# A change to a kernel

A Trainium2 kernel in raw Bass. Each change is traced through the code before it is run; then its result is given, and at the end why.

## The inputs

From the reference program:

~~~python
D_MODEL = 2048
BATCH = 1
SEQ = 512
DEPTH = 1
MLSTM_HEADS = 4
MLSTM_HEAD_DIM = 256
D_MLSTM = MLSTM_HEADS * MLSTM_HEAD_DIM
CHUNK = 128
FOURIER_GROUPS = 4
FOURIER_GROUP_DIM = 256
D_FOURIER = FOURIER_GROUPS * FOURIER_GROUP_DIM
N_BRANCHES = 2
N_EXPERTS = 16
CAPACITY_FACTOR = 2
D_EXPERT = 1024
EPS = 1e-6
N_GATE_COLS = 4 * MLSTM_HEADS
N_IN = 4 * D_MLSTM + D_FOURIER + N_GATE_COLS + N_BRANCHES * D_MODEL
kernel_name = "hybrid_mlstm_fnet_ec_moe_encoder"
_drawn_inputs = setup_inputs
def setup_inputs(seed: int = 0) -> dict:
    key = jax.random.key(seed)
    ks = jax.random.split(key, 16)
    f32 = jnp.float32
    nrm = lambda k, shape, fan_in: jax.random.normal(k, shape, f32) * (fan_in ** -0.5)
    x = jax.random.normal(ks[0], (BATCH, SEQ, D_MODEL), f32)
    norm1_g = 1.0 + 0.02 * jax.random.normal(ks[1], (DEPTH, D_MODEL), f32)
    w_in = nrm(ks[2], (DEPTH, D_MODEL, N_IN), D_MODEL)
    b_i = 0.1 * jax.random.normal(ks[3], (DEPTH, 2, MLSTM_HEADS), f32)
    b_f = 3.0 + 3.0 * jax.random.uniform(ks[4], (DEPTH, 2, MLSTM_HEADS), f32)
    b_if = jnp.stack([b_i[:, 0], b_f[:, 0], b_i[:, 1], b_f[:, 1]], axis=1)
    mh_g = 1.0 + 0.02 * jax.random.normal(ks[5], (DEPTH, D_MLSTM), f32)
    w_a = nrm(ks[6], (DEPTH, D_MLSTM, D_MODEL), D_MLSTM)
    w_b = nrm(ks[7], (DEPTH, D_FOURIER, D_MODEL), D_FOURIER)
    w_out = nrm(ks[8], (DEPTH, D_MODEL, D_MODEL), D_MODEL)
    norm2_g = 1.0 + 0.02 * jax.random.normal(ks[9], (DEPTH, D_MODEL), f32)
    w_router = nrm(ks[10], (DEPTH, D_MODEL, N_EXPERTS), D_MODEL)
    w1 = nrm(ks[11], (DEPTH, N_EXPERTS, D_MODEL, D_EXPERT), D_MODEL)
    w3 = nrm(ks[12], (DEPTH, N_EXPERTS, D_MODEL, D_EXPERT), D_MODEL)
    w2 = nrm(ks[13], (DEPTH, N_EXPERTS, D_EXPERT, D_MODEL), D_EXPERT)
    final_g = 1.0 + 0.02 * jax.random.normal(ks[14], (D_MODEL,), f32)
    return {"x": x, "norm1_g": norm1_g, "w_in": w_in, "b_if": b_if, "mh_g": mh_g,
            "w_a": w_a, "w_b": w_b, "w_out": w_out, "norm2_g": norm2_g,
            "w_router": w_router, "w1": w1, "w3": w3, "w2": w2, "final_g": final_g}
def setup_inputs(seed=0):
    import zlib
    import numpy as np
    out = dict(_drawn_inputs(seed))
    spreads = {}
    factors = {'mh_g': 7.095, 'norm2_g': 4.323, 'final_g': 2.786}
    for name, (base, spread) in spreads.items():
        noise = np.random.default_rng([zlib.crc32(name.encode()), seed]).standard_normal(out[name].shape)
        drawn = base * np.exp(spread * noise) if base else spread * noise
        out[name] = __import__('jax').numpy.asarray(drawn.astype(out[name].dtype))
    for name, factor in factors.items():
        out[name] = (out[name] * factor).astype(out[name].dtype)
    return out
~~~

## The kernel

This version passes the check below. Parts that the changes do not touch are left out, as marked.

~~~python
from contextlib import ExitStack
import numpy as np
import concourse.bass as bass
from concourse import mybir
ACT = mybir.ActivationFunctionType
ALU = mybir.AluOpType
F32 = mybir.dt.float32
F32R = mybir.dt.float32r
BF16 = mybir.dt.bfloat16
AXX = mybir.AxisListType.X
ds = bass.ds
P = 128
SEQ, D = 512, 2048
NT, KD = SEQ // P, D // P
H, DH = 4, 256
DM = H * DH
KM = DM // P
N_GATE = 4 * H
E, CAP, FE = 16, 64, 1024
KF = FE // P
EPS = 1e-6
NB = 512
COL_Q, COL_K, COL_V, COL_O, COL_U = (DM * i for i in range(5))
COL_IF = 5 * DM
COL_GA = COL_IF + N_GATE
COL_GB = COL_GA + D
MASKED = -1e30
DENSE_RING, DENSE_AHEAD = 4, 3
C_ID, C_IOTA, C_PAIR, C_SELI, C_SELF, C_MASK, C_SELROW = 0, 128, 256, 320, 384, 448, 1472
C_END = C_SELROW + 8 * P
def shape_constants():
# ... lines 32 to 43 left out
    c[:, C_MASK:C_MASK + NB] = np.tile(later, (1, NT))
    c[:, C_MASK + NB:C_MASK + 2 * NB] = np.tile(later.T, (1, NT))
# ... lines 46 to 50 left out
def build(nc, x, norm1_g, w_in, b_if, mh_g, w_a, w_b, w_out, norm2_g, w_router, w1, w3, w2, final_g,
# ... lines 52 to 54 left out
    KB = 1024
    BASE = 16512
    def sb(name, kb, shape, dt=F32):
        return nc.alloc_sbuf_tensor_at(name, shape, dt, offset=BASE + int(kb * KB))
    def sem(name):
        return ctx.enter_context(nc.semaphore(name))
# ... lines 61 to 66 left out
    xh = sb("xh", 44, [P, KD, NB], F32R)
    xl = sb("xl", 76, [P, KD, NB], F32R)
# ... lines 69 to 73 left out
    wif_h = sb("wif_h", 136, [P, KD, N_GATE], F32R)
    wif_l = sb("wif_l", 137, [P, KD, N_GATE], F32R)
# ... lines 76 to 79 left out
    uf = sb("uf", 172, [P, KM, NB])
    q_t = sb("q_t", 108, [P, 4, NB])
    k_t = sb("k_t", 116, [P, 4, NB])
    o_t = sb("o_t", 124, [P, 4, NB])
    v_aug = sb("v_aug", 132, [P, NT, 2, DH + 1])
    prob = sb("prob", 140.5, [P, 2, 10, P])
    hcomb = sb("hcomb", 150.5, [P, NT, DH])
    wgt = sb("wgt", 154.5, [P, 2, 2, NB])
    neg_m = sb("neg_m", 204, [64, NB])
    diag = sb("diag", 164.5, [P, 2, NB])
    a_col = sb("a_col", 9.75, [P, NT, 64])
    em_col = sb("em_col", 206, [P, NT, 64])
    sel_pair = sb("sel_pair", 162.5, [64, 4, P])
    r_g16 = sb("r_g16", 140.5, [N_GATE, NB])
    r_ones = sb("r_ones", 142.5, [64, NB])
    r_1 = sb("r_1", 144.5, [64, NB])
    r_2 = sb("r_2", 146.5, [64, NB])
    r_b = sb("r_b", 148.5, [64, NB])
    r_m = sb("r_m", 150.5, [64, NB])
    r_a = sb("r_a", 152.5, [64, NB])
    hm = sb("hm", 188, [P, KM, NB])
    merged = sb("merged", 108, [P, KD, NB])
    bh = sb("bh", 140, [P, KM, NB], F32R)
# ... lines 103 to 137 left out
    ps = ctx.enter_context(nc.psum_tensor("ps", [P, 8, NB], F32))
# ... lines 139 to 144 left out
    bif_col = small[0:N_GATE, 24:25]
# ... lines 146 to 154 left out
    def row_chunk(w, k, col, g):
        width = (w.shape[1] - col) // NB * NB
        block = w[k * P:(k + 2) * P, col:col + width].rearrange("(k p) (g n) -> p g k n", p=P, n=NB)
        return block[:, ds(g, 1)].rearrange("p g k n -> p (g k) n")
    A_N, C_N, D_N, E_N = 12, 32, 12, 16
    A_IT, C_IT, D_IT, E_IT = 2, 2, 4, 2
    A0 = 0
    C0 = A0 + A_N * A_IT
# ... lines 163 to 165 left out
    DENSE = E0 + E_N * E_IT
# ... lines 167 to 170 left out
    hi_ready, lo_ready, chunk_used = sem("hi_ready"), sem("lo_ready"), sem("chunk_used")
    neg_half_set = sem("neg_half_set")
    ss1_ready, rs1_mid, rs1_ready = sem("ss1_ready"), sem("rs1_mid"), sem("rs1_ready")
    x_scaled, xt_mm, xh_ready, xl_ready = sem("x_scaled"), sem("xt_mm"), sem("xh_ready"), sem("xl_ready")
    dft_hi_ready, dft_lo_ready = sem("dft_hi_ready"), sem("dft_lo_ready")
    uh_ready, ul_ready = sem("uh_ready"), sem("ul_ready")
    v_mm, vh_ready, vl_ready = sem("v_mm"), sem("vh_ready"), sem("vl_ready")
    uf_act, uf_dve = sem("uf_act"), sem("uf_dve")
    gates_mm, g16_ready, gsel_mm = sem("gates_mm"), sem("g16_ready"), sem("gsel_mm")
    rows_dve, rows_act, rows_t = sem("rows_dve"), sem("rows_act"), sem("rows_t")
    cols_ready, wif_hi_ready, wif_lo_ready = sem("cols_ready"), sem("wif_hi_ready"), sem("wif_lo_ready")
    mh_scaled = sem("mh_scaled")
    kq_act, kq_dve, v_act, v_dve, o_tanh = (sem("kq_act"), sem("kq_dve"), sem("v_act"), sem("v_dve"),
                                             sem("o_tanh"))
    sel_ready, ones_ready = sem("sel_ready"), sem("ones_ready")
    bc_mm, diag_ready, wgt_ready, sc_mm, p_ready = (sem("bc_mm"), sem("diag_ready"), sem("wgt_ready"),
                                                    sem("sc_mm"), sem("p_ready"))
    pv_mm, pv_out, c_chain = sem("pv_mm"), sem("pv_out"), sem("c_chain")
    ssh_ready, rsh_mid, rsh_ready, hn_ready, hn_t, hm_out, hm_ready = (
        sem("ssh_ready"), sem("rsh_mid"), sem("rsh_ready"), sem("hn_ready"), sem("hn_t"), sem("hm_out"), sem("hm_ready"))
    bh_ready, bl_ready = sem("bh_ready"), sem("bl_ready")
# ... lines 192 to 208 left out
    onehot_ready, gather_mm, xgh_ready, xgl_ready = (sem("onehot_ready"), sem("gather_mm"), sem("xgh_ready"),
                                                     sem("xgl_ready"))
# ... lines 211 to 221 left out
    E_CH = 24
    RING, E_HI = len(eraw), 3
    @block.sync
    def _(sp):
        def load(n0, per, i, j, src, slots=1):
            n = n0 + j
            if n >= 4 and slots:
                sp.wait_ge(chunk_used, i * per + (n - 4 + slots))
            sp.dma_start(raw[:, n % 4], src).then_inc(raw_in[n % 4], 16)
        sp.dma_start(cst[:, 0:C_MASK], consts[:, 0:C_MASK]).then_inc(ident_in, 16)
# ... lines 232 to 254 left out
        with sp.Fori(1, E_IT + 1) as turn:
            i = turn - 1
            for g in range(2):
                for j in range(8):
                    load(E0, E_N, i, 8 * g + j, row_chunk(w_out, 2 * j, 0, i * 2 + g))
        def load_expert(n, c, used=True):
            if used:
                sp.wait_ge(echunk_used, n * E_CH + (c - RING + 1))
# ... lines 263 to 272 left out
        for c in range(E_CH):
            if c == 0:
                sp.wait_ge(merged_ready, 2 * D_IT)
            if c == 4:
                sp.wait_ge(chunk_used, DENSE)
            load_expert(0, c, used=c >= RING)
        with sp.Fori(2, E + 1) as turn:
# ... lines 280 to 286 left out
    def _(act):
        copy = ACT.Copy
        def split_hi(n0, per, i, j):
            n = n0 + j
            act.wait_ge(raw_in[n % DENSE_RING], i * (per // DENSE_RING * 16) + 16 * (n // DENSE_RING + 1))
            if n >= DENSE_RING:
                act.wait_ge(chunk_used, i * per + (n - DENSE_RING + 1))
            act.activation(hi[:, n % DENSE_RING], raw[:, n % DENSE_RING], copy).then_inc(hi_ready, 1)
        for t in range(NT):
            act.dma_start(xin[:, t], x[t * P:(t + 1) * P, :]).then_inc(x_in[t], 16)
        act.dma_start(g1_col, norm1_g.rearrange("o (k p) -> p (o k)", p=P)).then_inc(vectors_in, 16)
        act.dma_start(g2_col, norm2_g.rearrange("o (k p) -> p (o k)", p=P)).then_inc(vectors_in, 16)
        act.dma_start(mh_col, mh_g.rearrange("o (k p) -> p (o k)", p=P)).then_inc(vectors_in, 16)
        act.dma_start(bif_col, b_if.rearrange("o a (h c) -> (o a h) c", c=1)).then_inc(vectors_in, 16)
        act.dma_start(wif[:], w_in[:, COL_IF:COL_IF + N_GATE].rearrange("(k p) n -> p k n", p=P)).then_inc(vectors_in, 16)
        act.dma_start(dft_raw[:], dft_channel.rearrange("(k p) n -> p k n", p=P)).then_inc(dft_in, 16)
        for t in range(NT):
# ... lines 304 to 308 left out
        for k in range(KD):
            act.wait_ge(xt_mm, k + 1)
            act.activation(xh[:, k], ps[:, k % 8], copy, scale=g1_col[:, k:k + 1]).then_inc(xh_ready, 1)
            if k >= KD - DENSE_AHEAD - 1 and k < KD - 1:
                split_hi(A0, 0, 0, k - (KD - DENSE_AHEAD - 1))
        act.wait_ge(dft_in, 16)
        act.wait_ge(ss1_ready, NT)
        act.activation(dft_hi[:], dft_raw[:], copy).then_inc(dft_hi_ready, 1)
        act.activation(wif_h[:], wif[:], copy).then_inc(wif_hi_ready, 1)
        for i in range(A_IT):
            for j in range(A_N):
                split_hi(A0 + i * A_N, 0, 0, j + DENSE_AHEAD)
                if i == 1 and j == 1:
                    act.wait_ge(gates_mm, 1)
                    act.activation(r_g16[:], ps[0:N_GATE, 4], ACT.Identity, bias=bif_col).then_inc(g16_ready, 1)
                if i == 1 and j == 3:
                    act.wait_ge(gsel_mm, 1)
                    act.activation(r_1[:], ps[0:64, 6], ACT.Abs).then_inc(rows_act, 1)
                    act.wait_ge(rows_act, 1)
                    act.activation(r_2[:], r_1[:], ACT.Exp, scale=-1.0).then_inc(rows_act, 1)
                    act.wait_ge(rows_act, 2)
                    act.activation(r_1[:], r_2[:], ACT.Ln, bias=1.0).then_inc(rows_act, 1)
                if i == 1 and j == 6:
                    act.wait_ge(rows_t, 1)
                    act.activation(a_col[:], ps[:, 7, 0:256].rearrange("p (t c) -> p t c", t=NT),
                                   copy).then_inc(cols_ready, 1)
                    act.activation(em_col[:], ps[:, 7, 256:512].rearrange("p (t c) -> p t c", t=NT), ACT.Exp,
                                   scale=-1.0).then_inc(cols_ready, 1)
                if j == 7:
                    act.wait_ge(chunk_used, A0 + i * A_N + 8)
                    for m in range(4):
                        act.activation(uh[:, m], ps[:, m], copy).then_inc(uh_ready, 1)
                    for b in range(8):
                        act.wait_ge(v_mm, 8 * i + b + 1)
                        act.activation(vh[:, b % 4, b // 4], ps[:, (4 + b) % 8], copy).then_inc(vh_ready, 1)
                if j == 11:
                    act.wait_ge(chunk_used, A0 + (i + 1) * A_N)
                    for m in range(2):
                        act.activation(uf[:, 4 * i + m], ps[:, 4 + m], copy).then_inc(uf_act, 1)
        def decay_weights(i, hh, ss):
            act.wait_ge(diag_ready, i * 4 + (2 * hh + 2))
            for s in ss:
                if s >= 2:
                    act.wait_ge(p_ready, i * 16 + (8 * hh + 2 * s - 2))
                elif hh:
                    act.wait_ge(p_ready, i * 16 + 8)
                for d in range(2):
                    bias = a_col[:, s, ds(i * 2 + (hh + 32 * d), 1)]
                    act.activation(wgt[:, d, s % 2, s * P:(s + 1) * P], diag[:, d, s * P:(s + 1) * P],
                                   ACT.Exp, bias=bias).then_inc(wgt_ready, 1)
                    rest = slice((s + 1) * P, NB) if d == 0 else slice(0, s * P)
                    if rest.stop > rest.start:
                        act.activation(wgt[:, d, s % 2, rest], ps[:, d, rest],
                                       ACT.Exp, bias=bias).then_inc(wgt_ready, 1)
        def head_squares(i, hh, ts):
            for t in ts:
                act.wait_ge(pv_out, i * 8 + (4 * hh + t + 1))
                if t or hh:
                    act.wait_ge(ssh_ready, i * 8 + (4 * hh + t))
                act.activation(junk_h[:], hcomb[:, t], ACT.Square, scale=DH ** -0.5,
                               accum_out=ssh[:, t:t + 1]).then_inc(ssh_ready, 1)
        with act.Fori(0, C_IT) as i:
            for j in range(C_N):
                split_hi(C0, C_N, i, j + DENSE_AHEAD)
                if j == 7:
                    act.wait_ge(chunk_used, i * C_N + (C0 + 8))
                    for m in range(2):
                        act.activation(k_t[:, m], ps[:, 4 + m], copy).then_inc(kq_act, 1)
                if j == 15:
                    act.wait_ge(chunk_used, i * C_N + (C0 + 16))
                    for m in range(2):
                        act.activation(q_t[:, m], ps[:, m], copy).then_inc(kq_act, 1)
                if j in (17, 18):
                    decay_weights(i, 0, (0, 1) if j == 17 else (2, 3))
                if j == 23:
                    act.wait_ge(chunk_used, i * C_N + (C0 + 24))
                    for t in range(2):
                        act.activation(v_aug[:, t, :, 0:DH], ps[:, 4 + t].rearrange("p (h d) -> p h d", h=2),
                                       copy).then_inc(v_act, 1)
                if j in (24, 25):
                    head_squares(i, 0, (0, 1) if j == 24 else (2, 3))
# ... lines 390 to 393 left out
                if j == 31:
                    act.wait_ge(chunk_used, i * C_N + (C0 + 32))
                    for m in range(4):
                        act.activation(o_t[:, m], ps[:, 4 + m], ACT.Tanh, scale=0.5).then_inc(o_tanh, 1)
        for half, base in ((0, D0), (1, D2)):
            src = hm if half else uf
            if half:
                act.wait_ge(chunk_used, D2)
            else:
                act.wait_ge(mh_scaled, 1)
                act.wait_ge(hm_ready, 4 * C_IT)
                act.wait_ge(hn_t, 2 * C_IT)
            for k in range(KM):
                act.activation(bh[:, k], src[:, k], copy,
                               scale=mh_col[:, k:k + 1] if half else 0.5).then_inc(bh_ready, 1)
            if not half:
                act.wait_ge(bl_ready, KM)
            def gated_group(i, first=False, last=False):
                for j in range(D_N):
                    split_hi(base, D_N, i, j + DENSE_AHEAD)
                    if j == 7:
                        act.wait_ge(chunk_used, i * D_N + (base + 8))
                        if not first:
                            act.wait_ge(merged_ready, i + D_IT * half)
                        for m in range(4):
                            act.activation(sig[:, m], ps[:, m], ACT.Tanh, scale=0.5).then_inc(sig_tanh, 1)
                    if j >= 8 and last:
                        for k in range(3 * (j - 8), 3 * (j - 7)):
                            act.activation(xh[:, k], merged[:, k], copy).then_inc(mh_ready, 1)
            if half == 0:
                gated_group(0, first=True)
# ... lines 425 to 437 left out
        def squares(g):
            act.wait_ge(x2_ready, 4 * g + 4)
            for t in range(NT):
                n = 4 * g + t
                if n:
                    act.wait_ge(sq2_ready, n)
                act.activation(junk_f[:], x2[:, t, g * NB:(g + 1) * NB], ACT.Square,
                               accum_out=ss2_parts[:, n:n + 1]).then_inc(sq2_ready, 1)
        def transposed_act(g):
            for c in range(2):
                act.wait_ge(x2t_mm, 4 * g + c + 1)
                act.activation(x2t[:, 4 * g + c], ps[:, 4 * (g % 2) + c], copy).then_inc(x2t_act, 1)
# ... lines 450 to 472 left out
        def split_ehi(n, c, first=False):
            act.wait_ge(eraw_in[c % RING], n * (E_CH // RING * 16) + 16 * (c // RING + 1))
            if not first:
                act.wait_ge(echunk_used, n * E_CH + (c - E_HI + 1))
            act.activation(ehi[:, c % E_HI], eraw[c % RING][:], copy).then_inc(ehi_ready, 1)
        def gathered_hi(n, half):
            act.wait_ge(gather_mm, 2 * n + (half + 1))
            act.activation(xg[:, 8 * half:8 * half + 8, 0:CAP], ps[:, half].rearrange("p (k n) -> p k n", k=8),
                           copy).then_inc(xgh_ready, 1)
        def onehot_bf16(n):
            act.wait_ge(onehot_ready, n + 1)
            act.activation(onehot_b[:], onehot[:, :, 0:CAP], copy).then_inc(onehot_b_ready, 1)
# ... lines 485 to 592 left out
    def _(dve):
        def split_lo(n0, per, i, j):
            n = n0 + j
            dve.wait_ge(hi_ready, i * per + (n + 1))
            at = n % DENSE_RING
            dve.tensor_tensor(lo[:, at], raw[:, at], hi[:, at].bitcast(F32),
                              ALU.subtract).then_inc(lo_ready, 1)
        for t in range(NT):
            dve.wait_ge(rs1_ready, t + 1)
            dve.tensor_scalar(xin[:, t], xin[:, t], rs1[:, t:t + 1], None, ALU.mult).then_inc(x_scaled, 1)
        for k in range(KD):
            dve.wait_ge(xh_ready, k + 1)
            dve.scalar_tensor_tensor(xl[:, k], ps[:, k % 8], g1_col[:, k:k + 1], xh[:, k].bitcast(F32),
                                     ALU.mult, ALU.subtract).then_inc(xl_ready, 1)
            if k >= KD - DENSE_AHEAD - 1 and k < KD - 1:
                split_lo(A0, 0, 0, k - (KD - DENSE_AHEAD - 1))
        dve.wait_ge(dft_hi_ready, 1)
        dve.tensor_tensor(dft_lo[:], dft_raw[:], dft_hi[:].bitcast(F32), ALU.subtract).then_inc(dft_lo_ready, 1)
        dve.wait_ge(wif_hi_ready, 1)
        dve.tensor_tensor(wif_l[:], wif[:], wif_h[:].bitcast(F32), ALU.subtract).then_inc(wif_lo_ready, 1)
        dve.tensor_scalar(mh_col, mh_col, 0.25, None, ALU.mult).then_inc(mh_scaled, 1)
        def log_gates():
            dve.wait_ge(gates_mm, 1)
            dve.memset(r_ones[:], 1.0).then_inc(rows_dve, 1)
            dve.memset(r_b[:], 0.0).then_inc(rows_dve, 1)
            dve.wait_ge(gsel_mm, 1)
            dve.wait_ge(rows_act, 3)
            dve.scalar_tensor_tensor(r_2[:], ps[0:64, 6], 0.0, r_1[:], ALU.min, ALU.subtract).then_inc(rows_dve, 1)
            dve.wait_ge(rows_dve, 3)
            dve.tensor_tensor_scan(r_b[0:4], r_ones[0:4], r_2[0:4], 0.0, ALU.mult, ALU.add).then_inc(rows_dve, 1)
            dve.tensor_tensor_scan(r_b[32:36, ::-1], r_ones[32:36, ::-1], r_2[32:36, ::-1], 0.0,
                                   ALU.mult, ALU.add).then_inc(rows_dve, 1)
            dve.wait_ge(rows_dve, 5)
            dve.tensor_tensor(r_a[:], ps[0:64, 5], r_b[:], ALU.subtract).then_inc(rows_dve, 1)
            dve.memset(r_m[:], 0.0).then_inc(rows_dve, 1)
            dve.wait_ge(rows_dve, 7)
# ... lines 629 to 631 left out
            dve.wait_ge(rows_dve, 9)
            dve.tensor_scalar(neg_m[:], r_m[:], -1.0, None, ALU.mult).then_inc(rows_dve, 1)
            dve.tensor_tensor(r_b[:], r_b[:], r_m[:], ALU.add).then_inc(rows_dve, 1)
        for i in range(A_IT):
            for j in range(A_N):
# ... lines 637 to 639 left out
                if j == 7:
                    for m in range(4):
                        dve.wait_ge(uh_ready, 4 * i + m + 1)
                        dve.tensor_tensor(ul[:, m], ps[:, m], uh[:, m].bitcast(F32),
                                          ALU.subtract).then_inc(ul_ready, 1)
                    for b in range(8):
                        dve.wait_ge(vh_ready, 8 * i + b + 1)
                        dve.tensor_tensor(vl[:, b % 4, b // 4], ps[:, (4 + b) % 8],
                                          vh[:, b % 4, b // 4].bitcast(F32), ALU.subtract).then_inc(vl_ready, 1)
                if j == 11:
                    dve.wait_ge(chunk_used, A0 + (i + 1) * A_N)
                    for m in range(2, 4):
                        dve.tensor_copy(uf[:, 4 * i + m], ps[:, 4 + m]).then_inc(uf_dve, 1)
        dve.wait_ge(tables_in, 16)
        def mask_diagonal(i, hh):
            for d in range(2):
                dve.wait_ge(bc_mm, i * 4 + (2 * hh + d + 1))
                dve.tensor_tensor(diag[:, d], ps[:, d], cst[:, C_MASK + d * NB:C_MASK + (d + 1) * NB],
                                  ALU.add).then_inc(diag_ready, 1)
        def probabilities(i, hh, ss):
            for s in ss:
                w_seen = (3, 7, 11, 14)[s]
                dve.wait_ge(sc_mm, i * 8 + (4 * hh + s + 1))
# ... lines 663 to 693 left out
        def head_norm(i, hh):
            dve.wait_ge(rsh_ready, i * 2 + (hh + 1))
            for t in range(NT):
                dve.tensor_scalar(hcomb[:, t], hcomb[:, t], rsh[:, t:t + 1], None, ALU.mult).then_inc(hn_ready, 1)
            dve.wait_ge(hn_t, i * 2 + (hh + 1))
            for c in range(2):
                dve.tensor_copy(hm[:, ds(i * 4 + (2 * hh + c), 1)].rearrange("p a b -> p (a b)"),
                                ps[:, c]).then_inc(hm_out, 1)
        with dve.Fori(0, C_IT) as i:
            for j in range(C_N):
                split_lo(C0, C_N, i, j + DENSE_AHEAD)
                if j == 7:
                    dve.wait_ge(chunk_used, i * C_N + (C0 + 8))
                    for m in range(2, 4):
                        dve.tensor_copy(k_t[:, m], ps[:, 4 + m]).then_inc(kq_dve, 1)
                    dve.tensor_copy(sel_pair[:].rearrange("p a b -> p (a b)"),
                                    cst[0:64, ds(i * 4 * P + C_SELROW, 4 * P)]).then_inc(sel_ready, 1)
                if j == 15:
                    dve.wait_ge(chunk_used, i * C_N + (C0 + 16))
                    for m in range(2, 4):
                        dve.tensor_copy(q_t[:, m], ps[:, m]).then_inc(kq_dve, 1)
# ... lines 715 to 717 left out
                if j == 23:
                    dve.wait_ge(chunk_used, i * C_N + (C0 + 24))
                    for t in range(2, 4):
                        dve.tensor_copy(v_aug[:, t, :, 0:DH],
# ... lines 722 to 741 left out
        def merged_lo(ks):
            for k in ks:
                dve.wait_ge(mh_ready, k + 1)
                dve.tensor_tensor(xl[:, k], merged[:, k], xh[:, k].bitcast(F32), ALU.subtract).then_inc(ml_ready, 1)
# ... lines 746 to 778 left out
        def add_out(g):
            dve.wait_ge(chunk_used, E0 + 8 * (g + 1))
            if g == 0:
                dve.wait_ge(x2_in, 16 * NT)
            for t in range(NT):
                dst = x2[:, t, g * NB:(g + 1) * NB]
                dve.tensor_tensor(dst, dst, ps[:, 4 * (g % 2) + t], ALU.add).then_inc(x2_ready, 1)
        def transposed_dve(g):
            for c in range(2, 4):
                dve.wait_ge(x2t_mm, 4 * g + c + 1)
                dve.tensor_copy(x2t[:, 4 * g + c], ps[:, 4 * (g % 2) + c]).then_inc(x2t_dve, 1)
        def add_logits(g):
            dve.wait_ge(logit_mm, g + 1)
            part = ps[:, 4 * (g % 2), 0:NT * E].rearrange("p (t e) -> p t e", t=NT)
            if g == 0:
                dve.tensor_copy(logit[:], part).then_inc(logit_added, 1)
            else:
                dve.wait_ge(logit_added, g)
                dve.tensor_tensor(logit[:], logit[:], part, ALU.add).then_inc(logit_added, 1)
# ... lines 798 to 818 left out
        def normed(t):
            dve.scalar_tensor_tensor(h2[:, t], x2[:, t], stat[:, 4 + t:5 + t], gain[:], ALU.mult,
                                     ALU.mult).then_inc(h2_ready, 1)
# ... lines 822 to 856 left out
        def rest(t):
            dve.wait_ge(part2_ready, t + 1)
            dve.tensor_tensor(h2_rest[:, t], h2[:, t], h2_parts[:, t, 1], ALU.subtract).then_inc(rest_ready, 1)
        dve.wait_ge(slot_mm, 1)
        dve.tensor_copy(slot[:, :, 0:E], ps[:, 6, 0:NT * E].rearrange("p (t e) -> p t e", t=NT)).then_inc(slot_ready, 1)
        def split_elo(n, c):
            dve.wait_ge(ehi_ready, n * E_CH + (c + 1))
            dve.tensor_tensor(elo[c % RING][:], eraw[c % RING][:], ehi[:, c % E_HI].bitcast(F32),
                              ALU.subtract).then_inc(elo_ready, 1)
        def gathered_lo(n, half):
            dve.wait_ge(xgh_ready, 2 * n + (half + 1))
            dve.tensor_tensor(xg[:, 8 * half:8 * half + 8, CAP:2 * CAP],
                              ps[:, half].rearrange("p (k n) -> p k n", k=8),
                              xg[:, 8 * half:8 * half + 8, 0:CAP].bitcast(F32),
                              ALU.subtract).then_inc(xgl_ready, 1)
        def build_onehot(n):
            dve.tensor_tensor(onehot[:], cst[:, C_IOTA:C_IOTA + P].unsqueeze(1).to_broadcast([P, NT, P]),
                              slot[:, :, ds(n, 1)].to_broadcast([P, NT, P]), ALU.is_equal).then_inc(onehot_ready, 1)
        def gate_out(n):
            dve.wait_ge(gate_g_mm, n + 1)
            dve.tensor_copy(gate[:], ps[:, 2, 0:1]).then_inc(gate_ready, 1)
# ... lines 878 to 886 left out
        def expert(n, last):
            for c in range(E_CH):
# ... lines 889 to 897 left out
                if c == 15:
# ... lines 899 to 903 left out
                    dve.tensor_tensor(hx[:, :, CAP:2 * CAP], h_f[:].rearrange("p (k n) -> p k n", k=KF),
                                      hx[:, :, 0:CAP].bitcast(F32), ALU.subtract).then_inc(hl_ready, 1)
                if c == 19:
                    gathered_lo(n + 1, 0)
                if c == 22:
                    gathered_lo(n + 1, 1)
                if c == 23:
                    for b in range(4):
                        dve.wait_ge(yh_ready, n * 4 + (b + 5))
                        dve.scalar_tensor_tensor(yl[:, b * NB:(b + 1) * NB], ps[:, 4 + b], gate[:, 0:1],
                                                 yh[:, b * NB:(b + 1) * NB].bitcast(F32), ALU.mult,
                                                 ALU.subtract).then_inc(yl_ready, 1)
                    dve.wait_ge(yl_ready, n * 4 + 8)
                    gate_out(n + 1)
# ... lines 918 to 921 left out
        def final_norm(t):
            dve.wait_ge(fg_in, 16)
            dve.wait_ge(rs3_ready, t + 1)
            dve.scalar_tensor_tensor(x2[:, t], x2[:, t], stat[:, 4 + t:5 + t], fgain[:], ALU.mult,
                                     ALU.mult).then_inc(fin_ready, 1)
# ... lines 927 to 937 left out
    def _(pe):
        def three(dst, wh, wl, mh, ml, first, last):
            pe.matmul(dst, wh, mh, start=first, stop=False)
            pe.matmul(dst, wh, ml, start=False, stop=False)
            return pe.matmul(dst, wl, mh, start=False, stop=last)
        def weights_stationary(n0, per, i, j, mh, ml, bank0, k0, k_total):
            n = n0 + j
            pe.wait_ge(lo_ready, i * per + (n + 1))
            for kk in range(2):
                k = k0 + kk
                for m in range(4):
                    cols = slice(m * P, (m + 1) * P)
                    ins = three(ps[:, bank0 + m], hi[:, n % DENSE_RING, kk, cols], lo[:, n % DENSE_RING, kk, cols],
                                mh[:, k], ml[:, k], k == 0, k == k_total - 1)
            ins.then_inc(chunk_used, 1)
        def tokens_stationary(n0, per, i, j, bank0, k0, k_total):
            n = n0 + j
            pe.wait_ge(lo_ready, i * per + (n + 1))
            for kk in range(2):
                k = k0 + kk
                for t in range(NT):
                    tok = slice(t * P, (t + 1) * P)
                    ins = three(ps[:, bank0 + t], xh[:, k, tok], xl[:, k, tok], hi[:, n % DENSE_RING, kk], lo[:, n % DENSE_RING, kk],
                                k == 0, k == k_total - 1)
            ins.then_inc(chunk_used, 1)
        pe.wait_ge(ident_in, 16)
        for t in range(NT):
# ... lines 965 to 972 left out
                ins = pe.transpose(ps[:, k % 8, t * P:(t + 1) * P], xin[:, t, k * P:(k + 1) * P], ident)
            ins.then_inc(xt_mm, 1)
        pe.wait_ge(xl_ready, 12)
        for i in range(A_IT):
            base = A0 + i * A_N
            for j in range(8):
                if i == 0:
                    pe.wait_ge(xl_ready, min(2 * j + 2, KD))
                weights_stationary(base, 0, 0, j, xh, xl, 0, 2 * j, KD)
                if i == 1 and j == 0:
                    pe.wait_ge(uf_act, 2)
                    pe.wait_ge(wif_lo_ready, 1)
                    for k in range(KD):
                        ins = three(ps[0:N_GATE, 4], wif_h[:, k], wif_l[:, k], xh[:, k], xl[:, k], k == 0, k == KD - 1)
                    ins.then_inc(gates_mm, 1)
                if i == 1 and j == 2:
                    pe.wait_ge(g16_ready, 1)
                    pe.wait_ge(uf_act, 2)
                    pe.wait_ge(uf_dve, 2)
                    pe.matmul(ps[0:64, 5], cst[0:N_GATE, C_SELI:C_SELI + 64], r_g16[:], start=True, stop=True)
                    pe.matmul(ps[0:64, 6], cst[0:N_GATE, C_SELF:C_SELF + 64], r_g16[:], start=True,
                              stop=True).then_inc(gsel_mm, 1)
                if i == 1 and j == 5:
                    pe.wait_ge(rows_dve, 11)
                    for r, row in enumerate((r_a, r_b)):
                        for t in range(NT):
                            at = r * 256 + t * 64
                            ins = pe.transpose(ps[:, 7, at:at + 64], row[:, t * P:(t + 1) * P], ident[0:64, 0:64])
                    ins.then_inc(rows_t, 1)
            if i == 1:
                pe.wait_ge(cols_ready, 2)
            if i == 0:
                pe.wait_ge(dft_lo_ready, 1)
            else:
                pe.wait_ge(uf_act, 2 * i)
                pe.wait_ge(uf_dve, 2 * i)
            pe.wait_ge(ul_ready, 4 * i + 4)
            for b in range(8):
                g, t = b // 4, b % 4
                tok = slice(t * P, (t + 1) * P)
                for k in range(2):
                    ins = three(ps[:, (4 + b) % 8], uh[:, 2 * g + k, tok], ul[:, 2 * g + k, tok],
                                dft_hi[:, k], dft_lo[:, k], k == 0, k == 1)
                ins.then_inc(v_mm, 1)
            pe.wait_ge(vl_ready, 8 * i + 8)
            for t in range(NT):
                n = base + 8 + t
                pe.wait_ge(lo_ready, n + 1)
                for m in range(4):
                    for cs in range(2):
                        c0 = cs * DH + (m % 2) * P
                        ins = three(ps[:, 4 + m], vh[:, t, m // 2, c0:c0 + P], vl[:, t, m // 2, c0:c0 + P],
                                    hi[:, n % DENSE_RING, cs], lo[:, n % DENSE_RING, cs], t == 0 and cs == 0, t == NT - 1 and cs == 1)
                ins.then_inc(chunk_used, 1)
        def decay_rows(i, hh):
            for d in range(2):
                pe.matmul(ps[:, d], sel_pair[:, 2 * hh + d], neg_m[:], start=True, stop=True).then_inc(bc_mm, 1)
        def scores(i, hh, ss):
            for s in ss:
                if s >= 2:
                    pe.wait_ge(p_ready, i * 16 + (8 * hh + 2 * s - 2))
                elif hh:
                    pe.wait_ge(pv_out, i * 8 + 4)
                for c in range(2):
                    ins = pe.matmul(ps[:, 2 + s % 2], k_t[:, 2 * hh + c, s * P:(s + 1) * P],
                                    q_t[:, 2 * hh + c], start=c == 0, stop=c == 1)
                ins.then_inc(sc_mm, 1)
# ... lines 1040 to 1052 left out
        def head_transpose(i, hh):
            pe.wait_ge(hn_ready, i * 8 + (4 * hh + 4))
            for t in range(NT):
                for c in range(2):
                    ins = pe.transpose(ps[:, c, t * P:(t + 1) * P], hcomb[:, t, c * P:(c + 1) * P], ident)
            ins.then_inc(hn_t, 1)
        pe.wait_ge(uf_act, 2 * A_IT)
        pe.wait_ge(uf_dve, 2 * A_IT)
        pe.wait_ge(ones_ready, 1)
        with pe.Fori(0, C_IT) as i:
            for j in range(8):
                weights_stationary(C0, C_N, i, j, xh, xl, 4, 2 * j, KD)
            for j in range(8):
                weights_stationary(C0, C_N, i, 8 + j, xh, xl, 0, 2 * j, KD)
            pe.wait_ge(kq_act, i * 4 + 2)
            pe.wait_ge(kq_dve, i * 4 + 2)
            for j in range(8):
                tokens_stationary(C0, C_N, i, 16 + j, 4, 2 * j, KD)
                if j == 1:
# ... lines 1072 to 1098 left out
            def gated_group(i, first):
                for j in range(8):
                    weights_stationary(base, D_N, i, j, xh, xl, 0, 2 * j, KD)
                pe.wait_ge(bl_ready, KM * (half + 1))
                if not first:
                    pe.wait_ge(merged_ready, i + D_IT * half)
                for j in range(4):
                    weights_stationary(base, D_N, i, 8 + j, bh, bl, 4, 2 * j, KM)
                pe.wait_ge(sig_tanh, i * 4 + (4 * D_IT * half + 4))
# ... lines 1108 to 1111 left out
        def transpose_x2(g):
            pe.wait_ge(x2_ready, 4 * g + 4)
            for c in range(4):
                for t in range(NT):
                    at = (4 * g + c) * P
                    ins = pe.transpose(ps[:, 4 * (g % 2) + c, t * P:(t + 1) * P], x2[:, t, at:at + P], ident)
                ins.then_inc(x2t_mm, 1)
        def logits(g):
            pe.wait_ge(x2t_act, 2 * g + 2)
            pe.wait_ge(x2t_dve, 2 * g + 2)
            if g == 0:
                pe.wait_ge(wg_ready, 1)
            for t in range(NT):
                for c in range(4):
                    k = 4 * g + c
                    ins = pe.matmul(ps[:, 4 * (g % 2), t * E:(t + 1) * E], x2t[:, k, t * P:(t + 1) * P], wif[:, k],
                                    start=c == 0, stop=c == 3)
            ins.then_inc(logit_mm, 1)
# ... lines 1130 to 1152 left out
        def gather(ks, done):
            for k in ks:
                dst, cols = ps[:, k // 8, (k % 8) * CAP:(k % 8 + 1) * CAP], slice(k * P, (k + 1) * P)
                for t in range(NT):
                    pe.matmul(dst, h2_parts[:, t, 0, cols], onehot_b[:, t], start=t == 0, stop=False)
                    pe.matmul(dst, h2_parts[:, t, 1, cols], onehot_b[:, t], start=False, stop=False)
                    ins = pe.matmul(dst, h2_rest[:, t, cols], onehot_b[:, t], start=False, stop=t == NT - 1)
            if done:
                ins.then_inc(gather_mm, 1)
        def gather_gate(g):
            for t in range(NT):
                ins = pe.matmul(ps[:, 2, 0:1], onehot[:, t], aff[:, t, ds(g, 1)], start=t == 0, stop=t == NT - 1)
            ins.then_inc(gate_g_mm, 1)
        def scatter(blk):
            t, b = blk // 4, blk % 4
            tok, cols = slice(t * P, (t + 1) * P), slice(b * NB, (b + 1) * NB)
            pe.matmul(ps[:, 4 + b], onehot_t[:, tok], yh[:, cols], start=True, stop=False)
            pe.matmul(ps[:, 4 + b], onehot_t[:, tok], yl[:, cols], start=False, stop=True).then_inc(sc_out_mm, 1)
        pe.wait_ge(onehot_b_ready, 1)
        pe.wait_ge(rest_ready, 2)
        pe.wait_ge(rest_p_ready, 2)
        gather(range(0, 8), True)
        gather(range(8, 16), True)
        gather_gate(0)
        with pe.Fori(0, E) as n:
            pe.wait_ge(xgl_ready, n * 2 + 2)
            for c in range(E_CH):
                if c == 8:
                    pe.wait_ge(gate_ready, n + 1)
                if c == 16:
                    pe.wait_ge(hl_ready, n + 1)
                    pe.wait_ge(scat_out, n * 16 + 16)
                pe.wait_ge(elo_ready, n * E_CH + (c + 1))
                if c < 16:
                    for kk in range(2):
                        k = 2 * (c % 8) + kk
                        for half in range(2):
# ... lines 1190 to 1246 left out
_INS = ["x", "norm1_g", "w_in", "b_if", "mh_g", "w_a", "w_b", "w_out", "norm2_g", "w_router", "w1", "w3", "w2",
        "final_g"]
def kernel(**inputs):
    import concourse.bacc as bacc
    from concourse.bass_utils import run_bass_kernel_spmd
    nc = bacc.Bacc("TRN2", target_bir_lowering=False, num_devices=1)
    arrays = {f"in_{n}": np.ascontiguousarray(inputs[n]) for n in _INS}
    arrays["in_consts"], arrays["in_dft_channel"], arrays["in_dft_token"] = shape_constants()
    views = {n: nc.dram_tensor(n, a.shape, mybir.dt.from_np(a.dtype), kind="ExternalInput").ap()
             for n, a in arrays.items()}
    out = nc.dram_tensor("out", (1, SEQ, D), F32, kind="ExternalOutput").ap()
    make(nc, views, out)
    return run_bass_kernel_spmd(nc, [arrays], core_ids=[0]).results[0]["out"]
def make(nc, v, out):
    build(nc, v["in_x"].rearrange("b s d -> (b s) d"), v["in_norm1_g"],
          v["in_w_in"].rearrange("l d n -> (l d) n"), v["in_b_if"], v["in_mh_g"],
          v["in_w_a"].rearrange("l d n -> (l d) n"), v["in_w_b"].rearrange("l d n -> (l d) n"),
          v["in_w_out"].rearrange("l d n -> (l d) n"), v["in_norm2_g"],
          v["in_w_router"].rearrange("l d n -> (l d) n"),
          v["in_w1"].rearrange("l e d n -> (l e) d n"), v["in_w3"].rearrange("l e d n -> (l e) d n"),
          v["in_w2"].rearrange("l e d n -> (l e) d n"), v["in_final_g"], v["in_consts"], v["in_dft_channel"],
          v["in_dft_token"], out.rearrange("b s d -> (b s) d"))
~~~

## The check

Each version is built for the chip and then run in the instruction-level simulator with its race detector on. The run must end, and the outputs must be finite and agree with the reference within bounds. A version can fail by a data race, a semaphore race, a deadlock, NaN or inf, wrong values, a read of memory that it has not written, or a refusal by the build. The simulator fills memory that was never written with NaN and refuses most reads of bytes that still belong to an earlier tile.

## Change 1, to the kernel above

~~~diff
--- before.py
+++ after.py
@@ -86,11 +86,13 @@
     hcomb = sb("hcomb", 150.5, [P, NT, DH])
     wgt = sb("wgt", 154.5, [P, 2, 2, NB])
     neg_m = sb("neg_m", 204, [64, NB])
+    negm_h = sb("negm_h", 168.5, [64, NB], F32R)
+    negm_l = sb("negm_l", 204, [64, NB], F32R)
     diag = sb("diag", 164.5, [P, 2, NB])
     a_col = sb("a_col", 9.75, [P, NT, 64])
     em_col = sb("em_col", 206, [P, NT, 64])
-    sel_pair = sb("sel_pair", 162.5, [64, 4, P])
-    r_g16 = sb("r_g16", 140.5, [N_GATE, NB])
+    sel_pair = sb("sel_pair", 162.5, [64, 4, P], F32R)
+    r_g16 = sb("r_g16", 188, [N_GATE, NB])
     r_ones = sb("r_ones", 142.5, [64, NB])
     r_1 = sb("r_1", 144.5, [64, NB])
     r_2 = sb("r_2", 146.5, [64, NB])
@@ -179,7 +181,7 @@
     gates_mm, g16_ready, gsel_mm = sem("gates_mm"), sem("g16_ready"), sem("gsel_mm")
     rows_dve, rows_act, rows_t = sem("rows_dve"), sem("rows_act"), sem("rows_t")
     cols_ready, wif_hi_ready, wif_lo_ready = sem("cols_ready"), sem("wif_hi_ready"), sem("wif_lo_ready")
-    mh_scaled = sem("mh_scaled")
+    mh_scaled, negm_hi_ready, negm_lo_ready = sem("mh_scaled"), sem("negm_hi_ready"), sem("negm_lo_ready")
     kq_act, kq_dve, v_act, v_dve, o_tanh = (sem("kq_act"), sem("kq_dve"), sem("v_act"), sem("v_dve"),
                                              sem("o_tanh"))
     sel_ready, ones_ready = sem("sel_ready"), sem("ones_ready")
@@ -318,9 +320,6 @@
         for i in range(A_IT):
             for j in range(A_N):
                 split_hi(A0 + i * A_N, 0, 0, j + DENSE_AHEAD)
-                if i == 1 and j == 1:
-                    act.wait_ge(gates_mm, 1)
-                    act.activation(r_g16[:], ps[0:N_GATE, 4], ACT.Identity, bias=bif_col).then_inc(g16_ready, 1)
                 if i == 1 and j == 3:
                     act.wait_ge(gsel_mm, 1)
                     act.activation(r_1[:], ps[0:64, 6], ACT.Abs).then_inc(rows_act, 1)
@@ -328,16 +327,19 @@
                     act.activation(r_2[:], r_1[:], ACT.Exp, scale=-1.0).then_inc(rows_act, 1)
                     act.wait_ge(rows_act, 2)
                     act.activation(r_1[:], r_2[:], ACT.Ln, bias=1.0).then_inc(rows_act, 1)
-                if i == 1 and j == 6:
-                    act.wait_ge(rows_t, 1)
-                    act.activation(a_col[:], ps[:, 7, 0:256].rearrange("p (t c) -> p t c", t=NT),
-                                   copy).then_inc(cols_ready, 1)
-                    act.activation(em_col[:], ps[:, 7, 256:512].rearrange("p (t c) -> p t c", t=NT), ACT.Exp,
-                                   scale=-1.0).then_inc(cols_ready, 1)
                 if j == 7:
                     act.wait_ge(chunk_used, A0 + i * A_N + 8)
                     for m in range(4):
                         act.activation(uh[:, m], ps[:, m], copy).then_inc(uh_ready, 1)
+                    if i == 0:
+                        act.wait_ge(gates_mm, 1)
+                        act.activation(r_g16[:], ps[0:N_GATE, 7], ACT.Identity, bias=bif_col).then_inc(g16_ready, 1)
+                    else:
+                        act.wait_ge(rows_t, 1)
+                        act.activation(a_col[:], ps[:, 7, 0:256].rearrange("p (t c) -> p t c", t=NT),
+                                       copy).then_inc(cols_ready, 1)
+                        act.activation(em_col[:], ps[:, 7, 256:512].rearrange("p (t c) -> p t c", t=NT), ACT.Exp,
+                                       scale=-1.0).then_inc(cols_ready, 1)
                     for b in range(8):
                         act.wait_ge(v_mm, 8 * i + b + 1)
                         act.activation(vh[:, b % 4, b // 4], ps[:, (4 + b) % 8], copy).then_inc(vh_ready, 1)
@@ -345,6 +347,8 @@
                     act.wait_ge(chunk_used, A0 + (i + 1) * A_N)
                     for m in range(2):
                         act.activation(uf[:, 4 * i + m], ps[:, 4 + m], copy).then_inc(uf_act, 1)
+        act.wait_ge(chunk_used, C0)
+        act.activation(negm_h[:], neg_m[:], copy).then_inc(negm_hi_ready, 1)
         def decay_weights(i, hh, ss):
             act.wait_ge(diag_ready, i * 4 + (2 * hh + 2))
             for s in ss:
@@ -650,6 +654,8 @@
                     dve.wait_ge(chunk_used, A0 + (i + 1) * A_N)
                     for m in range(2, 4):
                         dve.tensor_copy(uf[:, 4 * i + m], ps[:, 4 + m]).then_inc(uf_dve, 1)
+        dve.wait_ge(negm_hi_ready, 1)
+        dve.tensor_tensor(negm_l[:], neg_m[:], negm_h[:].bitcast(F32), ALU.subtract).then_inc(negm_lo_ready, 1)
         dve.wait_ge(tables_in, 16)
         def mask_diagonal(i, hh):
             for d in range(2):
@@ -979,11 +985,10 @@
                 if i == 0:
                     pe.wait_ge(xl_ready, min(2 * j + 2, KD))
                 weights_stationary(base, 0, 0, j, xh, xl, 0, 2 * j, KD)
-                if i == 1 and j == 0:
-                    pe.wait_ge(uf_act, 2)
+                if i == 0 and j == 7:
                     pe.wait_ge(wif_lo_ready, 1)
                     for k in range(KD):
-                        ins = three(ps[0:N_GATE, 4], wif_h[:, k], wif_l[:, k], xh[:, k], xl[:, k], k == 0, k == KD - 1)
+                        ins = three(ps[0:N_GATE, 7], wif_h[:, k], wif_l[:, k], xh[:, k], xl[:, k], k == 0, k == KD - 1)
                     ins.then_inc(gates_mm, 1)
                 if i == 1 and j == 2:
                     pe.wait_ge(g16_ready, 1)
@@ -992,15 +997,13 @@
                     pe.matmul(ps[0:64, 5], cst[0:N_GATE, C_SELI:C_SELI + 64], r_g16[:], start=True, stop=True)
                     pe.matmul(ps[0:64, 6], cst[0:N_GATE, C_SELF:C_SELF + 64], r_g16[:], start=True,
                               stop=True).then_inc(gsel_mm, 1)
-                if i == 1 and j == 5:
+                if i == 1 and j == 7:
                     pe.wait_ge(rows_dve, 11)
                     for r, row in enumerate((r_a, r_b)):
                         for t in range(NT):
                             at = r * 256 + t * 64
                             ins = pe.transpose(ps[:, 7, at:at + 64], row[:, t * P:(t + 1) * P], ident[0:64, 0:64])
                     ins.then_inc(rows_t, 1)
-            if i == 1:
-                pe.wait_ge(cols_ready, 2)
             if i == 0:
                 pe.wait_ge(dft_lo_ready, 1)
             else:
@@ -1010,6 +1013,10 @@
             for b in range(8):
                 g, t = b // 4, b % 4
                 tok = slice(t * P, (t + 1) * P)
+                if i == 0 and b == 3:
+                    pe.wait_ge(g16_ready, 1)
+                if i == 1 and b == 3:
+                    pe.wait_ge(cols_ready, 2)
                 for k in range(2):
                     ins = three(ps[:, (4 + b) % 8], uh[:, 2 * g + k, tok], ul[:, 2 * g + k, tok],
                                 dft_hi[:, k], dft_lo[:, k], k == 0, k == 1)
@@ -1026,7 +1033,8 @@
                 ins.then_inc(chunk_used, 1)
         def decay_rows(i, hh):
             for d in range(2):
-                pe.matmul(ps[:, d], sel_pair[:, 2 * hh + d], neg_m[:], start=True, stop=True).then_inc(bc_mm, 1)
+                pe.matmul(ps[:, d], sel_pair[:, 2 * hh + d], negm_h[:], start=True, stop=False)
+                pe.matmul(ps[:, d], sel_pair[:, 2 * hh + d], negm_l[:], start=False, stop=True).then_inc(bc_mm, 1)
         def scores(i, hh, ss):
             for s in ss:
                 if s >= 2:
@@ -1059,6 +1067,7 @@
         pe.wait_ge(uf_act, 2 * A_IT)
         pe.wait_ge(uf_dve, 2 * A_IT)
         pe.wait_ge(ones_ready, 1)
+        pe.wait_ge(negm_lo_ready, 1)
         with pe.Fori(0, C_IT) as i:
             for j in range(8):
                 weights_stationary(C0, C_N, i, j, xh, xl, 4, 2 * j, KD)
@@ -1175,8 +1184,9 @@
         gather(range(8, 16), True)
         gather_gate(0)
         with pe.Fori(0, E) as n:
-            pe.wait_ge(xgl_ready, n * 2 + 2)
             for c in range(E_CH):
+                if c in (0, 4):
+                    pe.wait_ge(xgl_ready, n * 2 + (1 if c == 0 else 2))
                 if c == 8:
                     pe.wait_ge(gate_ready, n + 1)
                 if c == 16:
~~~

### Trace

1. Hunks in order.
- `negm_h` F32R at 168.5 KB, `negm_l` F32R at 204 KB over `neg_m`; `sel_pair` becomes F32R; `r_g16` moves from 140.5 to 188.
- New semaphores `negm_hi_ready`, `negm_lo_ready`.
- ACT: the `r_g16` read moves from bank 4 (i=1, j=1) to bank 7 (i=0, j=7); the `a_col`/`em_col` reads move from j=6 to j=7.
- ACT and DVE split `neg_m` after phase A.
- PE: gate products move to i=0, j=7, bank 7; row transposes move from j=5 to j=7; bank-7 waits move to b=3.
- `decay_rows` becomes two F32R matmuls; a `negm_lo_ready` wait is added.
- Expert loop: `xgl_ready` wait `n*2+2` at turn start becomes `2n+1` at c=0 and `2n+2` at c=4.

2. Gate products in bank 7. The previous users are the x transposes k=7 and k=15. At i=0, j=7, `pe.wait_ge(xl_ready, min(2 * j + 2, KD))` is 16, and DVE's `xl` follows `xh_ready`, so both readers of bank 7 are finished. `wif_lo_ready` covers both wif operands. The main products sit in banks 0..3. The next writer of bank 7 is b=3, since (4+3)%8 = 7, and it waits `g16_ready` 1. The group starts at k=0 and stops at k=15, alone in its bank.

3. Does ACT deadlock with PE at i=0? ACT waits `chunk_used` 8, writes `uh`, then waits `gates_mm` 1, which PE raises without needing ACT. PE b=0..2 need only `dft_lo_ready` 1 and `ul_ready` 4. PE b=3 waits for `r_g16`, which ACT does before any `v_mm` wait. No cycle.

4. Bank 7 at i=1. The i=0 contents are `uf` m=3, copied by DVE. PE's `uf_dve` 2 wait at j=2 precedes the transposes at j=7. `rows_t` goes to 1, ACT reads twice, `cols_ready` reaches 2, and b=3 waits 2. Banks 5 and 6 are rewritten by b=1 and b=2: their readers end before `rows_dve` 11, which PE waits at j=7, and `rows_act` 3 is inside that chain. Bank 4 is covered by `uf_act` 2. Order holds.

5. `gates_mm` now fires in turn 0, and `log_gates` begins with `dve.wait_ge(gates_mm, 1)` then memsets of `r_ones` (142.5) and `r_b` (148.5). Can these hit turn-0 operands that PE still reads? Its call is in left-out lines. If it is in turn 1, as the i=1 consumers suggest, DVE has already passed `chunk_used` 12 at i=0, j=11, after PE's last turn-0 read. That ordering replaces the lost one.

6. Transposes at j=7 come after chunk 20 is counted. ACT may write `uh` after `chunk_used` 20 while PE reads `r_a`/`r_b` at 148.5..154.5. The offsets of `uh` and `ul` are left out. Writes of `vh` are ordered: ACT waits `rows_t` first. Likewise the phase-A tenant at 188, if any, is not printed; `hm` there is first written in phase C, after the `gsel_mm` matmuls have read `r_g16`.

7. `neg_m` split. `neg_m` is the tenth `rows_dve` increment; PE waited 11 before later chunks and ACT waits `chunk_used` 24. `negm_h` occupies 168.5..170.5: `diag` is 4 KB from 164.5 and ends at 168.5, and `uf` starts at 172, so the printed phase-C buffers are clear. The offset of `junk_h` is not printed. `negm_l` overwrites `neg_m` element for element with equal width, after `negm_hi_ready`; ACT's read is finished by then. PE waits `negm_lo_ready` 1 before the first `decay_rows`. ACT needs only chunk 24 from PE, so no cycle arises.

8. Operands of `decay_rows`: all F32R, 64 partitions, 128 stationary columns, 512 moving columns. Rows 4..31 and 36..63 come from `r_m` memset to 0.0, hence finite. Selector constants are copied by DVE into F32R. High plus low restores the value closely. `start=True, stop=False` then `start=False, stop=True` adds in one bank, and `bc_mm` still rises once per d. Values close.

9. Expert data wait. Half 0 of `xg` is k=0..7, half 1 is k=8..15. With `k = 2 * (c % 8) + kk`, c=0..3 reads k=0..7 and c=4 first reads k=8. For n=0 the waits are 1 and 2; n=7: 15 and 16; n=15: 31 and 32. As far as SBUF operands go the split is exact.

10. The removed wait also protected PSUM. `gather` writes `ps[:, k // 8]`: banks 0 and 1. `gathered_hi(n, 1)` and `gathered_lo(n, 1)` read bank 1, and `xgl_ready` 2n+2 says DVE has finished. Which banks does c=0 write? The destination is in left-out lines, but printed waits confine it. Banks 4..7 hold scatter output until `scat_out` at c=16, so c<16 must stay in 0..3. `gate[:]` is read from `ps[:, 2, 0:1]`, and PE's `gate_ready` wait stands at c=8; `gate` is no PE operand there, so that wait frees bank 2. Products for c<8 therefore avoid bank 2, and the two `half` outputs, of 512 columns each for the 1024-wide expert weight, fit banks 0 and 1. Under that reading c=0, half=1 starts in bank 1 with only half 0's read guaranteed.

11. Does `elo_ready` cover it? At turn n+1, c=0, PE also waits `elo_ready` at (n+1)*24+1. DVE performs `gathered_lo(n + 1, 1)` at c=22. The ehi ring has three slots (`E_HI` = 3), and the `echunk_used` wait of `split_ehi` allows a lead of two chunks: at DVE's c=22 the split can be chunk 24, next turn's c=0, placed at the head of the iteration as in the C loop. The exact placement is left out. If the split precedes the gather read, `elo_ready` does not cover bank 1. The split wait would gain nothing if it did cover, which also speaks for an early split. `xgl_ready` 2n+1 says nothing about the second read, by ACT or by DVE. The Trainium skill's PSUM page says that PE writing a bank while another engine accesses it in the same quadrant is a collision, with no arbitration.

12. Could a deadlock arise from the two waits? Both increments are made by DVE at c=19 and c=22 of the previous turn, or before the loop for n=0, so no.

13. Weighing. The early gates, the moved transposes and the F32R split close on printed lines except for unseen offsets. The strongest fault is bank 1: PE's c=0 write against the reads of the second gathered half, once `n * 2 + 2` no longer stands before it. It rests on inferred destinations and an inferred split position. The forecast is a data race in PSUM; overlap of an unseen buffer with the moved rows would be a race too.

Verdict before the run: it fails with a data race (chance of passing: 36 in 100).

### Result

The version failed with a data race.

~~~text
PsumBankConflict: PSUM bank conflict (core 0): PE WRITE(ps) and the earlier Activation READ(ps) both use PSUM bank 1, partitions 0-31, and nothing orders them: the earlier instruction is Activation instruction #487 and engine PE is only synchronized with Activation instructions through #486.
Prior Instruction I-2067 : ACT Activation wait:S[gather_mm]>=2 out=[dt.float32r@xg_128_set+1024:[[2048, 128], [128, 8], [1, 64]]] in=[dt.float32@ps_set+512:[[4096, 128], [1, 512]], 0, 1, 0] func=ActivationFunctionType.Copy  update:S[xgh_ready]++1
Current Instruction I-8118 :  PE Matmult out=[dt.float32@ps_set+512:[[4096, 128], [1, 512]]] in=[dt.float32r@ehi_123_set+512:[[6144, 128], [1, 512]], dt.float32r@xg_128_set:[[2048, 128], [1, 128]]] start_tensor_calc=True stop_tensor_calc=False tile_size=(128, 128) tile_position=(0, 0) 
~~~

## Trying a fix

Step 10 found this fault. The message's PE write to PSUM bank 1 is turn 0's c=0 product for `half` 1; Activation #487 is `gathered_hi(0, 1)`, waiting `gather_mm` 2. The repair needs `xgl_ready` at `n * 2 + 2` before c=0, covering both readers.

~~~diff
--- before.py
+++ after.py
@@ -1186,6 +1186,6 @@
         with pe.Fori(0, E) as n:
             for c in range(E_CH):
-                if c in (0, 4):
-                    pe.wait_ge(xgl_ready, n * 2 + (1 if c == 0 else 2))
+                if c == 0:
+                    pe.wait_ge(xgl_ready, n * 2 + 2)
                 if c == 8:
                     pe.wait_ge(gate_ready, n + 1)
~~~

`xgl_ready` 2n+2 follows DVE's second read of bank 1, which itself waits for the Activation read, so both precede the first expert product. The count is the one the passing kernel waited for, raised before the turn, so no deadlock appears. The early gates, moved transposes and two-part `neg_m` remain. The run reached the expert loop without a reported race in them; what remains is mainly their effect on the values and any later conflict. Chance of passing: 88 in 100.

The patched version passed the check.

The pass confirms that `n * 2 + 2` before c=0 closes the reported conflict; the patched version was not run on a chip. It cures the fault, at the price of the split: c=0..3 can no longer start on half 0 alone. The destination lines are left out, but the message gives bank 1 and bears out the label "`half` 1": the matmul reads `ehi` from column 512 against k=0 of `xg`. The race itself needs the wait only before the first write to bank 1, so the try's "before c=0" is sufficient and slightly earlier than needed. The gate, transpose and `neg_m` hunks passed together; no run tested one alone. The printed code shows no second place to mend.

## Why change 1 failed

The rule, from the failing message and the PSUM page of the Trainium skill, is that two engines on one bank and quadrant must be ordered. Before the change, `n * 2 + 2` at the head of each turn ordered both readers of bank 1.

A chip could be harmed: an actual overlap raises `PSUM_COLLISION` with wrong data, and without overlap nothing keeps the matmul from overwriting gathered values before they are read.

The trace in hindsight. Step 10 decided it: it saw that the removed wait also guarded bank 1 against the second half's readers. Its destination banks were inferred from left-out lines; the message confirms bank 1 for the matmul. Step 11's account of where the split stands in later turns was a guess, and the reported pair does not settle it: the read waits `gather_mm` 2, so it is the one before the loop, and it was already unordered with turn 0's first product in bank 1.

The doubts about unseen offsets in steps 6 and 7 are settled as far as the check goes: the patched version keeps all those hunks and passes.

To carry over. When a wait on a semaphore raised after PSUM evacuation is split or moved later so that matmuls start sooner, check the banks those matmuls write against the evacuating reads on every engine, as well as the SBUF operands they read.
